# A change to a kernel

A Trainium2 kernel in raw Bass. Each change is traced through the code before it is run; then its result is given, and at the end why.

## The inputs

From the reference program:

~~~python
D_MODEL = 1024
BATCH = 1
SEQ = 512
DEPTH = 2
CHUNK = 128
RET_HEADS = 4
RET_QK_DIM = 128
RET_V_DIM = 256
RET_QK_WIDTH = RET_HEADS * RET_QK_DIM
RET_V_WIDTH = RET_HEADS * RET_V_DIM
GMLP_GROUPS = 4
GMLP_WIDTH = D_MODEL
GMLP_GROUP_DIM = GMLP_WIDTH // GMLP_GROUPS
POOL_WINDOWS = (2, 4, 8, 16)
POOL_GROUPS = 4
POOL_WIDTH = D_MODEL
POOL_GROUP_DIM = POOL_WIDTH // POOL_GROUPS
N_BRANCH = 3
BRANCH_WIDTH = D_MODEL
D_FF = 4 * D_MODEL
N_MOD = 6
ROPE_BASE = 10000.0
EPS = 1e-6
SPLITS = (RET_QK_WIDTH, RET_QK_WIDTH, RET_V_WIDTH, RET_V_WIDTH,
          GMLP_WIDTH, GMLP_WIDTH, POOL_WIDTH, N_BRANCH * D_MODEL)
D_IN = 2 * RET_QK_WIDTH + 2 * RET_V_WIDTH + 2 * GMLP_WIDTH + POOL_WIDTH + N_BRANCH * D_MODEL
N_A_LAYERS = DEPTH // 2
N_B_LAYERS = DEPTH - N_A_LAYERS
A_HEADS = 16
A_HEAD_DIM = D_MODEL // A_HEADS
A_QKV_WIDTH = 3 * A_HEADS * A_HEAD_DIM
Q_BLOCK = 128
B_GROUPS = ((128, 1), (512, 4), (2048, 16))
B_N_GROUPS = len(B_GROUPS)
B_HEADS_PER_GROUP = 8
def setup_inputs(seed=0):
    out = dict(first_inputs(seed))
    for name, value in second_inputs(seed + 1).items():
        if name != "x":
            out[name + "_2"] = value
    return out
def setup_inputs(seed=0):
    import zlib
    import numpy as np
    out = dict(_drawn_inputs(seed))
    spreads = {}
    factors = {'norm1': 4.821,
     'norm2': 3.449,
     'bs_gmlp': 2.72,
     'vnorm_gmlp': 8.0,
     'b_pool': 29.19,
     'kv_norm_g_2': 3.232,
     'ffn_conv_b_2': 2.869}
    for name, (base, spread) in spreads.items():
        noise = np.random.default_rng([zlib.crc32(name.encode()), seed]).standard_normal(out[name].shape)
        drawn = base * np.exp(spread * noise) if base else spread * noise
        out[name] = __import__('jax').numpy.asarray(drawn.astype(out[name].dtype))
    for name, factor in factors.items():
        out[name] = (out[name] * factor).astype(out[name].dtype)
    return out
~~~

## The kernel

This version passes the check below. Parts that the changes do not touch are left out, as marked.

~~~python
from contextlib import ExitStack, contextmanager
import numpy as np
import concourse.bass as bass
from concourse import mybir
F32 = mybir.dt.float32
F32R = mybir.dt.float32r
I32 = mybir.dt.int32
ACT = mybir.ActivationFunctionType
ALU = mybir.AluOpType
AX = mybir.AxisListType
P = 128
S = 512
D = 1024
KT = D // P
TT = S // P
LAYERS = 2
R_HEADS, R_V = 4, 256
A_HEADS = 16
FF2 = 2816
SLABS = (8, 8, 6)
EPS = 1e-6
NEG = -1e30
RING = 4
ADA_TICKS = ((0, 1), (2, 3, 4), (5, 6), (7,))
# ... lines 25 to 30 stand in the diff
FIRST_MOD = (8, 0, None, 9, 10, 2, 11, 3, 12, 4, 13, 5, 14, 6, 15, 7)
FIRST_SHIFT = tuple(n for n, m in enumerate(FIRST_MOD) if m is None)
SHIFT_BANK = (3,)
POOL_RESTS = 7
LAYER_TILES = N_ADA + 8 * 8 + 3 * 16 + 4 + 8 * 7
LAYER_BANKS = LAYER_TILES - N_ADA + 4
FFN2_TILES = 2 * sum(SLABS) + 8 * len(SLABS)
TILES = LAYERS * LAYER_TILES + (16 + 8 + 8 + FFN2_TILES) + (12 + 12 + 12 + 4 + FFN2_TILES)
# ... lines 39 to 53 left out
    def value(self, back=0):
        return self.n - back if self.off is None else self.off + (self.n - back)
    def next(self, k=1):
        self.n += k
        return self.value()
# ... lines 59 to 63 left out
def repeat(eng, trips, steps):
    saved = [(c, c.n, c.off, k) for c, k in steps.items()]
    with eng.Fori(0, trips) as i:
        for c, _, off, k in saved:
            c.off = i * k if off is None else off + i * k
        yield i
        for c, n, _, k in saved:
            assert c.n == n + k, f"a pass adds {c.n - n}, not {k}: {[x.n - m for x, m, _, _ in saved]}"
    for c, n, off, k in saved:
        c.n, c.off = n + k * trips, off
def build(nc, stream, first, xT, crow, pos, consts, decay, tables, ws, bs, vec2, wf, outT):
    with ExitStack() as ctx:
        def sb(name, shape, dt=F32):
            return ctx.enter_context(nc.sbuf_tensor(name, shape, dt))
        def sem(name):
            return ctx.enter_context(nc.semaphore(name))
        raw = sb("raw", [P, RING, TILE])
        hi = sb("hi", [P, RING, TILE], F32R)
        lo = sb("lo", [P, RING, TILE], F32R)
        x = sb("x", [P, KT, S])
        with nc.sbuf_tensor("hH", [P, KT, S], F32R) as hH, nc.sbuf_tensor("hL", [P, KT, S], F32R) as hL:
            pass
        hF = sb("hF", [P, 2 * KT * S])
        with nc.sbuf_tensor("yH", [P, KT, S], F32R) as yH, nc.sbuf_tensor("yL", [P, KT, S], F32R) as yL:
            pass
        yF = sb("yF", [P, 2 * KT * S])
        with nc.sbuf_tensor("halved", [P, 3 * KT, S], F32R) as halved:
            pass
        act3 = sb("act3", [P, 3 * KT, S])
        halfB, halfA, halfM = halved[:, KT:2 * KT], halved[:, 0:KT], halved[:, 2 * KT:3 * KT]
        A, B, M = act3[:, 0:KT], act3[:, KT:2 * KT], act3[:, 2 * KT:3 * KT]
        st = sb("st", [P, 4, S])
        with nc.sbuf_tensor("tabR", [P, 4, S], F32R) as tabR:
            pass
        tab = sb("tab", [P, 3072])
# ... lines 99 to 104 stand in the diff
        mod = sb("mod", [P, N_ADA])
        geff = sb("geff", [P, 8])
# ... lines 107 to 112 left out
        pb = ctx.enter_context(nc.psum_tensor("pb", [P, 8, S], F32))
        dec = tab[:, 0:2048].rearrange("p (h s) -> p h s", h=R_HEADS)
        cosT, sinT = tab[:, 2048:2560], tab[:, 2560:3072]
        dist, tri = tab[:, 2048:3072], tab[:, 2560:3072]
# ... lines 117 to 124 stand in the diff
        first_root, first_rows = tab[:, 0:S], tab[:, S:2 * S]
        Mf = act3[:, 2 * KT:3 * KT].rearrange("p k s -> p (k s)")
# ... lines 127 to 138 left out
        lower, upper = slice(0, 64), slice(64, P)
# ... lines 140 to 211 left out
        midH, midL = halved[:, KT:2 * KT], halved[:, 2 * KT:3 * KT]
        quarters = lambda a: a.rearrange("p a (b c) -> p (a b) c", b=2)
        KH, TH = (slice(0, 4), slice(4, KT)), (slice(0, S // 2), slice(S // 2, S))
# ... lines 215 to 218 left out
        tokL = [None, hL[:, KH[0], TH[1]]] + [quarters(halved[:, 4 * n - 6:4 * n - 4]) for n in range(2, 5)]
        e_at = lambda q, i=None: slice(12 + 6 * q, 15 + 6 * q) if i is None else 12 + 6 * q + i - 2
# ... lines 221 to 226 stand in the diff
        r_tok = stat[:, 8:12]
        mcol = sb("mcol", [P, 64])
        negc = sb("negc", [P, 64])
        landed = [sem(f"landed{s}") for s in range(RING)]
        first_in = [sem(f"first_in{n}") for n in range(N_FIRST)]
        shift_full = sem("shift_full")
        hi_ready = sem("hi_ready")
        lo_ready = sem("lo_ready")
        tile_done = sem("tile_done")
        half_full = sem("half_full")
        token_full = sem("token_full")
        bank_free = sem("bank_free")
# ... lines 239 to 284 left out
        s1_ready = sem("s1_ready")
        w_sums = sem("w_sums")
        e_hi = sem("e_hi")
        e_lo = sem("e_lo")
# ... lines 289 to 294 stand in the diff
        score_full = sem("score_full")
# ... lines 296 to 351 left out
        product = sem("product")
        product_hi = sem("product_hi")
# ... lines 354 to 365 left out
        def _(sp):
            freed = Count()
            def into_ring(n):
                sp.wait_ge(lo_ready, freed.next())
                sp.dma_start(raw[:, n % RING], stream[n]).then_inc(landed[n % RING], 16)
            def into_place(a, b):
                for m in range(a, b):
                    sp.dma_start(first_at(m), first[m]).then_inc(first_in[m], 16)
            sp.dma_start(cst[:, 0:C_ONES], consts[:, 0:C_ONES]).then_inc(setup_in, 16)
            sp.dma_start(scr[:, 0:S].bitcast(I32), pos).then_inc(pos_in, 16)
            for n in range(4):
                sp.dma_start(x[:, 2 * n:2 * n + 2], xT[:, 2 * n:2 * n + 2]).then_inc(x_in[n], 16)
# ... lines 378 to 386 left out
            sp.dma_start(cst[:, C_ONES:C_ALL], consts[:, C_ONES:C_ALL]).then_inc(fold_in, 16)
            early = 3 * RING
            for n in range(RING, early):
# ... lines 390 to 400 stand in the diff
                sp.dma_start(outT[:, n:n + size, c], act3[:, n:n + size, c]).then_inc(out_done, 16)
            sp.wait_ge(out_done, 16 * len(OUTS))
        @block.gpsimd
        def _(pool):
            banks, layers, vecs, sq, osq, osr, lr = Count(4), Count(), Count(), Count(), Count(), Count(), Count()
# ... lines 406 to 443 left out
            def token_sums(l):
# ... lines 445 to 452 left out
                pool.tensor_tensor(t_raw[2], t_raw[2], h_part(1, 0, 0), ALU.add)
# ... lines 454 to 466 stand in the diff
                pool.drain().then_inc(s1_ready, 1)
                pool.tensor_tensor(e2, a21, a11, ALU.subtract)
# ... lines 469 to 474 stand in the diff
                    pool.wait_ge(hi_ready, k + 1)
                    pool.tensor_tensor(lo[:, k], raw[:, k], hi[:, k].bitcast(F32), ALU.subtract)
                    pool.drain().then_inc(lo_ready, 1)
# ... lines 478 to 481 left out
            for l in range(LAYERS):
# ... lines 483 to 485 left out
                pool.dma_start(Mf[:, 3072:4096], crow.to_broadcast([P, D])).then_inc(c_row_in, 16)
# ... lines 487 to 510 left out
            pool.wait_ge(layer_done, 1 + LAYERS)
# ... lines 512 to 514 left out
            for p in range(A_HEADS // 2):
# ... lines 516 to 526 left out
                for hp in range(2):
                    late = summed_A(p, hp)[:, 2 * P:3 * P]
                    pool.tensor_tensor(late, late, probsA(p, hp, 3), ALU.add)
                pool.drain().then_inc(sT_summed, 1)
# ... lines 531 to 536 stand in the diff
            pool.wait_ge(bank_free, banks.next(12))
            for p in range(B_PAIRS):
# ... lines 539 to 551 left out
            for p in range(B_PAIRS):
                if p >= 2:
                    pool.wait_ge(b_total, p - 1)
                for u in (1, 2):
                    for hp in range(2):
                        pool.wait_ge(bT_exp, 2 * (4 * p + u) + hp + 1)
                        total = summed_B(p, hp)
                        if u == 1:
                            first, second = (yF[:, (2 * n + hp) * S:(2 * n + hp + 1) * S] for n in range(2))
                            pool.tensor_tensor(total, first, second, ALU.add)
                        else:
                            natural = total.rearrange("p (b r) -> p b r", r=4)
                            part = probs_B(u, hp).rearrange("p (r b) -> p b r", r=4)
                            pool.tensor_tensor(natural, natural, part, ALU.add)
                        pool.drain().then_inc(b_summed, 1)
                if p >= 2:
                    pool.wait_ge(b_y_hi, p - 1)
                    pool.tensor_tensor(yBL[:, p - 2], out_B(p - 2)[1], yBH[:, p - 2].bitcast(F32), ALU.subtract)
# ... lines 570 to 575 stand in the diff
            tiles, banks = Count(4), Count()
            h_k, y_k, half_k = Count(), Count(), Count()
# ... lines 578 to 586 left out
            def tile_T(s, aH, aL, ks=KT, ready=None, ada=False, between={}):
                pe.wait_ge(lo_ready, tiles.next(5 if ada and s == 3 else 1))
                pe.wait_ge(bank_free, banks.next())
# ... lines 590 to 620 left out
            def tiles_T(n, aH, aL, ready, ks=KT, peel=False, ada=False, between={}):
                if peel:
                    first_T(aH, aL, ready, ks, between)
                    n -= RING
                    ready = None
                with repeat(pe, n // RING, {tiles: RING + 4 * ada, banks: RING}):
                    for s in range(RING):
                        tile_T(s, aH, aL, ks, ready if s == 0 else None, ada)
# ... lines 629 to 913 left out
            for l in range(LAYERS):
# ... lines 915 to 1022 left out
                if l < LAYERS - 1:
                    for n in range(6):
                        tile_T(n % RING, yH, yL, ready=None if n else (y_ready, y_k.value()))
                    last_tiles_halved(yH, yL)
# ... lines 1027 to 1033 stand in the diff
                    if j == 0:
# ... lines 1035 to 1041 stand in the diff
                    else:
                        tiles_T(8, midH, midL, (y_ready, y_k.value()), ks=n, peel=True)
                    y_k.next(n)
# ... lines 1045 to 1183 left out
                if p + 1 < A_HEADS // 2:
                    sums_A(p)
# ... lines 1186 to 1192 stand in the diff
            pe.wait_ge(r_turned, 1)
            for t in range(TT):
# ... lines 1195 to 1199 left out
            def row_item(p, c):
# ... lines 1201 to 1205 left out
                ks = slice((c - 1) * P, (c + 1) * P) if c else qs
# ... lines 1207 to 1299 left out
            for k in range(3):
                pe.wait_ge(y_ready, y_k.value() + k + 1)
                for s in range(2):
                    if k == 0:
                        pe.wait_ge(lo_ready, tiles.next())
                        pe.wait_ge(bank_free, banks.next(2))
                    for e in range(2):
                        slice_B(s, e, k)
            pe.wait_ge(y_ready, y_k.value() + 4)
# ... lines 1309 to 1313 left out
            for s in range(2, RING):
                pe.wait_ge(lo_ready, tiles.next())
                for e in range(2):
# ... lines 1317 to 1323 stand in the diff
        def _(act):
            split, done, stf = Count(), Count(4), Count()
            land = [Count() for _ in range(RING)]
# ... lines 1327 to 1329 left out
            def tick(s, static=None, ada=False):
                s = (s + AHEAD) % RING
                if static is not None and static + AHEAD >= TILES:
                    return
                at_land = land[s].next(16)
                if ada:
                    return
                act.wait_ge(landed[s], at_land)
                act.wait_ge(tile_done, split.next())
                act.activation(hi[:, s], raw[:, s], ACT.Copy).then_inc(hi_ready, 1)
# ... lines 1340 to 1350 left out
            def tiles_T(n, drain, uses_st=True, last=False, peel=False, ada=False, x_steps={}):
                def body(i, first=False):
                    for s in range(RING):
                        t = None if not last else TILES - RING * (n // RING - i) + s
                        if ada:
                            for j in ADA_TICKS[s]:
                                tick(j, ada=j < RING)
                        elif s or not first:
                            tick(s, t)
                        act.wait_ge(tile_done, done.next())
                        drain(i, s)
                if peel:
                    body(0, True)
                    bodies(n // RING - 1, {**({stf: RING} if uses_st else {}), **x_steps}, lambda i: body(i + 1))
                    return
                bodies(n // RING, {**({stf: RING} if uses_st else {}), **x_steps, **(dict(ada_ring) if ada else {})},
                       body, last)
# ... lines 1368 to 1562 left out
                def drain(i, s):
                    to_st(s, func=ACT.Identity if s % 2 else ACT.Sigmoid)
                tiles_T(16, drain, ada=ada)
            of, means, oa = Count(1), Count(), Count()
            for l in range(LAYERS):
                def drain_to(first, func):
                    def drain(i, s):
                        act.activation(act3[:, at(i * RING + s + first), :], pb[:, s:s + 1], func
                                       ).then_inc(bank_free, 1)
                    return drain
                def drain_tok(first, func):
                    def drain(i, t):
                        act.activation(act3[:, bass.ds(i + first + 2 * t, 1), :], pb[:, t:t + 1], func
                                       ).then_inc(bank_free, 1)
# ... lines 1577 to 1620 left out
                tiles_T(8, drain_to(0, ACT.Gelu_apprx_tanh), uses_st=False, ada=True)
                for n in range(KT):
                    s = n % RING
                    tick(s)
                    act.wait_ge(tile_done, done.next())
                    act.wait_ge(y_ready, l * 56 + (8 + n + 1))
                    act.activation(A[:, n], pb[:, s], ACT.Copy).then_inc(bank_free, 1)
                pairs()
                for g in range(4):
                    tick(g)
                    act.wait_ge(tile_done, done.next())
# ... lines 1632 to 1642 left out
                    to_x_halved(mod[:, 0:8])
                else:
# ... lines 1645 to 1654 stand in the diff
                        act.activation(A[:, s], A[:, s], ACT.Silu).then_inc(gated, 1)
                    if j:
                        tick(0)
# ... lines 1658 to 1679 stand in the diff
                for n in range(8):
                    s = n % RING
# ... lines 1682 to 1685 left out
                    act.activation(halved[:, first + n], st[:, s], ACT.Copy).then_inc(qk_hi, 1)
            split_hi(0)
            act.wait_ge(f_full, 1)
            act.activation(zT[0:32], pb[0:32, 4], ACT.Copy).then_inc(zT_ready, 1)
# ... lines 1690 to 1697 left out
            for g in range(2):
                for s in range(RING):
                    tick(s)
                if g:
                    act.wait_ge(max_full, 1)
                    for a in (0, 64):
                        act.activation(mRow[a:a + 16], pb[0:16, 7], ACT.Copy, scale=-1.0).then_inc(max_row, 1)
# ... lines 1705 to 1833 left out
        def _(dve):
# ... lines 1835 to 1851 left out
            def tick(s, static=None, ada=None, width=TILE):
                s = (s + AHEAD) % RING
                if static is not None and static + AHEAD >= TILES:
                    return
                at_land = land[s].next(16)
                if ada is not None:
                    dve.wait_ge(landed[s], at_land)
                    ada_sum(s, ada)
                    return
                dve.wait_ge(hi_ready, split.next())
                dve.tensor_tensor(lo[:, s, 0:width], raw[:, s, 0:width], hi[:, s, 0:width].bitcast(F32), ALU.subtract
                                  ).then_inc(lo_ready, 1)
# ... lines 1864 to 2034 left out
            def add_to_x(n, last=False, gate=None, final=False, peel=False):
                def add(i, s):
                    k = at(i * RING + s)
                    if gate is None:
                        dve.tensor_tensor(x[:, k], pb[:, s:s + 1], x[:, k], ALU.add).then_inc(bank_free, 1)
                    else:
                        dve.scalar_tensor_tensor(x[:, k], pb[:, s:s + 1], mod[:, at(i * RING + s + gate)], x[:, k],
                                                 ALU.mult, ALU.add).then_inc(bank_free, 1)
                    ins = dve.drain()
                    if final:
                        ins.then_inc(x_added, 1)
                tiles_T(n, add, last=last, peel=peel, from_bank=True)
# ... lines 2047 to 2240 left out
            for l in range(LAYERS):
# ... lines 2242 to 2406 left out
                else:
                    dve.wait_ge(vec_in, 16)
                    dve.tensor_tensor(gain2[:], v2[:, W_FIN1:W_FIN1 + 8], v2[:, W_MIX:W_MIX + 8], ALU.mult)
                    dve.drain().then_inc(gain_ready, 1)
# ... lines 2411 to 2416 stand in the diff
                dve.drain()
                dve.scalar_tensor_tensor(rows, root_sq, 1.5, rows, ALU.add, ALU.mult)
# ... lines 2419 to 2446 stand in the diff
                        dve.wait_ge(c_ready, cr.next())
                        dve.scalar_tensor_tensor(c[:, 1:S], u[:, 0:S - 1], w[1], c[:, 1:S], ALU.mult, ALU.add)
                        dve.drain()
                        dve.scalar_tensor_tensor(c[:, 2:S], u[:, 0:S - 2], w[0], c[:, 2:S], ALU.mult, ALU.add)
# ... lines 2451 to 2462 stand in the diff
            dve.drain()
            dve.tensor_tensor(wfHL[:, :, 16:32], w3, wfHL[:, :, 0:16].bitcast(F32), ALU.subtract)
# ... lines 2465 to 2480 left out
            def tiles_split(scale, hi_at, dst):
# ... lines 2482 to 2484 left out
                for n in range(8):
# ... lines 2486 to 2488 left out
                    drained.next()
# ... lines 2490 to 2723 left out
def tiles_t(w):
    k, c = w.shape
    t = w.reshape(k // P, P, c // P, P).transpose(2, 1, 0, 3).reshape(c // P, P, k)
    return np.pad(t, ((0, 0), (0, 0), (0, TILE - k))) if k < TILE else t
# ... lines 2728 to 2737 left out
def kernel(**inputs):
# ... lines 2739 to 2743 left out
    for l in range(LAYERS):
# ... lines 2745 to 2749 left out
        own, late = ada[l], ada[(l + 1) % LAYERS]
        parts += [tiles_t(q), tiles_t(k), tiles_n(v), tiles_t(g),
# ... lines 2752 to 2754 left out
                  tiles_t(a["w_out"][l])]
        for n in range(4):
# ... lines 2757 to 2765 stand in the diff
    wkv = a["w_kv_2"]
    wo = tiles_t(a["b_w_out_2"][0])[:, :, 0:512].reshape(4, 2, P, 512).transpose(0, 2, 1, 3).reshape(4, P, TILE)
    parts += [tiles_t(a["b_w_q_2"][0]), tiles_t(wkv[:, 0:1536]), tiles_n(wkv[:, 1536:3072]), wo, *conv_ffn(1)]
    stream = np.concatenate(parts)
    late = iter(tiles_t(a["w_ada"][0][:, 0:D])[list(FIRST_ON_PE)])
    first = np.stack([next(late) if m is None else ada[0][m] for m in FIRST_MOD])
# ... lines 2772 to 2780 left out
    data = {
# ... lines 2782 to 2786 left out
        "ws": np.ascontiguousarray(a["ws_gmlp"].transpose(0, 3, 1, 2).reshape(LAYERS, P, 512)),
        "bs": a["bs_gmlp"].reshape(LAYERS, 512),
# ... lines 2789 to 2795 stand in the diff
    r = run_bass_kernel_spmd(nc, [data], core_ids=[0])
    return np.ascontiguousarray(r.results[0]["outT"].transpose(1, 0, 2).reshape(D, S).T)[None]
~~~

## The check

Each version is built for the chip and then run in the instruction-level simulator with its race detector on. The run must end, and the outputs must be finite and agree with the reference within bounds. A version can fail by a data race, a semaphore race, a deadlock, NaN or inf, wrong values, a read of memory that it has not written, or a refusal by the build. The simulator fills memory that was never written with NaN and refuses most reads of bytes that still belong to an earlier tile.

## Change 1, to the kernel above

~~~diff
--- before.py
+++ after.py
@@ -25,6 +25,8 @@
 AHEAD = RING - 1
 TILE = KT * P
 FAST_SLABS, FAST_GROUPS = (1, 2, 3), 4
+FAST_1 = 2 * len(FAST_SLABS) * FAST_GROUPS
+FAST_DOWN = (0, 1)
 N_ADA = 6 * D // P
 N_FIRST = 16
 FIRST_ON_PE = (1,)
@@ -99,6 +101,9 @@
         with nc.sbuf_tensor("scrR", [P, 1280], F32R) as scrR:
             pass
         scr = sb("scr", [P, 1280])
+        with nc.sbuf_tensor("extR", [P, 6, S], F32R) as extR:
+            pass
+        ext = sb("ext", [P, 6, S])
         cst = sb("cst", [P, C_ALL])
         v1 = cst[:, C_VEC:C_VEC + LAYERS * V_ALL]
         v2 = sb("v2", [P, W_ALL])
@@ -117,8 +122,8 @@
         wsT = scr[:, 0:512].rearrange("p (g t) -> p g t", g=4)
         bsb = scr[:, 512:1024].rearrange("p (g t) -> p g t", g=4)
         ident, fold = cst[:, C_ID:C_ID + P], cst[:, C_FOLD:C_FOLD + 16]
-        zT = tab[:, 0:S]
-        rows = tab[:, S:2 * S]
+        zT = tab[:, S:2 * S]
+        rows = tab[:, 0:S]
         ones, causal = cst[:, C_ONES:C_ONES + P], cst[:, C_CAUSAL:C_CAUSAL + P]
         edge = cst[:, C_EDGE:C_EDGE + 64].rearrange("p (g t) -> p g t", g=4)
         epsc, mean_col = cst[:, C_EPS:C_EPS + 1], cst[:, C_MEAN:C_MEAN + 1]
@@ -221,6 +226,20 @@
         eH_at = lambda q, i=None: slice(15 + 6 * q, 18 + 6 * q) if i is None else 15 + 6 * q + i - 2
         kept = lambda q, i: st[:].rearrange("p a s -> p (a s)")[:, (4 * q + i) * 256:(4 * q + i + 1) * 256]
         fast_at = lambda l, j, g: (l * len(FAST_SLABS) + j - 1) * FAST_GROUPS + g
+        flat_hF = hF[:].rearrange("p (i k t) -> p i k t", i=8, k=4)
+        d_tokens = [a[:].rearrange("p k s -> p (k s)").rearrange("p (i k t) -> p i k t", i=4, k=4) for a in (hH, hL)]
+        d_raw = lambda i, k: flat_hF[:, 3 + i, k]
+        d_tokH = lambda i: d_tokens[0][:, i - 1]
+        d_tokL = lambda i: d_tokens[1][:, i - 1]
+        d_sum = lambda q: act3[:, 4:7] if q else ext[:, 0:3]
+        d_sumL = lambda q: halved[:, 4:7] if q else extR[:, 0:3]
+        d_sumH = lambda q: tabR[:, 1:4] if q else extR[:, 3:6]
+        d_even = act3[:, 7]
+        d_at = lambda layer, j, g: FAST_1 + (layer * len(FAST_DOWN) + j) * FAST_GROUPS + g
+        d_slab = lambda layer, j: layer * len(FAST_DOWN) + j
+        d_tile = lambda layer, j: (LAYERS * LAYER_TILES + 32 + layer * (FFN2_TILES + 40)
+                                   + sum(2 * n + KT for n in SLABS[:j]) + 2 * SLABS[j])
+        d_product = lambda layer, j: layer * (sum(SLABS) - 1) + sum(SLABS[:j])
         gain2 = sb("gain2", [P, 8])
         stat2 = sb("stat2", [P, 16])
         r_first, r_resid = stat2[:, 0:4], stat2[:, 8:12]
@@ -289,6 +308,11 @@
         p_full = sem("p_full")
         p_kept = sem("p_kept")
         d_ready = sem("d_ready")
+        m_sums = sem("m_sums")
+        m_last = sem("m_last")
+        m_hi = sem("m_hi")
+        m_lo = sem("m_lo")
+        x_part = sem("x_part")
         hidden_hi = sem("hidden_hi")
         y_ready = sem("y_ready")
         rope_ready = sem("rope_ready")
@@ -390,11 +414,23 @@
                 into_ring(n)
                 if n == early - 4:
                     sp.dma_start(tab[:, 0:2048], decay).then_inc(dec_in, 16)
-            with repeat(sp, (TILES - early) // RING, {freed: RING}) as i:
-                for s in range(RING):
-                    sp.wait_ge(lo_ready, freed.next())
-                    sp.dma_start(raw[:, s], stream[bass.ds(i * RING + (early + s), 1)].rearrange("a p c -> (a p) c")
-                                 ).then_inc(landed[s], 16)
+            def into_ring_from(a, b):
+                with repeat(sp, (b - a) // RING, {freed: RING}) as i:
+                    for s in range(RING):
+                        sp.wait_ge(lo_ready, freed.next())
+                        sp.dma_start(raw[:, s], stream[bass.ds(i * RING + (a + s), 1)].rearrange("a p c -> (a p) c")
+                                     ).then_inc(landed[s], 16)
+            loaded = early
+            for layer in range(LAYERS):
+                for j in FAST_DOWN:
+                    n = d_tile(layer, j) + RING
+                    into_ring_from(loaded, n)
+                    for g in range(FAST_GROUPS):
+                        sp.wait_ge(w_sums, d_at(layer, j, g) + 1)
+                        into_ring(n + 2 * g)
+                        into_ring(n + 2 * g + 1)
+                    loaded = n + KT
+            into_ring_from(loaded, TILES)
             for half, n, size in OUTS:
                 c = HALF[half]
                 sp.wait_ge(out_ready, KT * half + n + size)
@@ -454,13 +490,20 @@
                 pool.drain().then_inc(t_sums, 1)
             def weight_sums(l, j, g):
                 n, q = (l + 1) * LAYER_TILES - 64 + 16 * j + 2 * g, g % 2
-                s0, s1 = 2 * q, 2 * q + 1
+                at = fast_at(l, j, g)
+                four_sums(n, [act3[:, e_at(q, i)] for i in (2, 3, 4)], 5 * (at - 1) if at >= 2 else None)
+            def down_sums(layer, j, g):
+                e, at = d_sum(g % 2), d_at(layer, j, g)
+                four_sums(d_tile(layer, j) + 2 * g, [e[:, i] for i in range(3)],
+                          5 * (at - 1) + (2 if g == 2 else 0))
+            def four_sums(n, sums, unread):
+                s0, s1 = n % RING, n % RING + 1
                 a11, a12, a21, a22 = raw[:, s0, 0:S], raw[:, s0, S:2 * S], raw[:, s1, 0:S], raw[:, s1, S:2 * S]
-                e2, e3, e4 = (act3[:, e_at(q, i)] for i in (2, 3, 4))
+                e2, e3, e4 = sums
                 pool.wait_ge(landed[s0], 16 * (n // RING + 1))
                 pool.wait_ge(landed[s1], 16 * (n // RING + 1))
-                if fast_at(l, j, g) >= 2:
-                    pool.wait_ge(p_full, 5 * (fast_at(l, j, g) - 1))
+                if unread is not None:
+                    pool.wait_ge(p_full, unread)
                 pool.tensor_tensor(e3, a11, a21, ALU.subtract)
                 pool.drain()
                 pool.tensor_tensor(a21, a21, a22, ALU.add)
@@ -469,6 +512,30 @@
                 pool.drain()
                 pool.tensor_tensor(e4, a12, e2, ALU.subtract)
                 pool.drain().then_inc(w_sums, 1)
+            def middle_sums(layer):
+                for j in FAST_DOWN:
+                    made = d_product(layer, j)
+                    for k in range(4):
+                        b1, b2 = d_even, A[:, 2]
+                        t1, t2, t3, t4 = (d_raw(i, k) for i in (1, 2, 3, 4))
+                        if k == 2:
+                            down_sums(layer, j, 0)
+                        if k == 3:
+                            down_sums(layer, j, 1)
+                        pool.wait_ge(product, made + 2 * k + 1)
+                        pool.tensor_tensor(t1, b1[:, TH[1]], b1[:, TH[0]], ALU.subtract)
+                        if k == 3:
+                            pool.drain().then_inc(m_sums, 1)
+                            break
+                        pool.wait_ge(product, made + 2 * k + 2)
+                        pool.tensor_tensor(t3, b2[:, TH[1]], b1[:, TH[1]], ALU.subtract)
+                        pool.drain()
+                        pool.tensor_tensor(t2, t3, b1[:, TH[0]], ALU.add)
+                        pool.drain()
+                        pool.tensor_tensor(t4, b2[:, TH[0]], t2, ALU.subtract)
+                        pool.drain().then_inc(m_sums, 1)
+                    down_sums(layer, j, 2)
+                    down_sums(layer, j, 3)
             sq.next(KT)
             for k in range(POOL_RESTS):
                 if k < RING:
@@ -531,6 +598,7 @@
             pool.wait_ge(y_ready, 56 * LAYERS + 8)
             pool.dma_start(dist, tables[:, 0:2 * S]).then_inc(dist_in, 16)
             sum_all(split=True)
+            middle_sums(0)
             sum_all()
             banks.next(24 + 8 + FFN2_TILES + 12)
             pool.wait_ge(dist_in, 16)
@@ -570,6 +638,7 @@
                     pool.drain().then_inc(y_ready, 1)
             banks.next(12)
             sum_all(split=True)
+            middle_sums(1)
             sum_last()
         @block.tensor
         def _(pe):
@@ -1027,7 +1096,82 @@
                 else:
                     tiles_T(8, yH, yL, (y_ready, y_k.value()))
                 y_k.next(8)
-            def conv_ffn(mean_at, last=False):
+            def down_group(layer, j, g, y0):
+                q, at = g % 2, d_at(layer, j, g)
+                p0, p1, t_all = d_at(layer, j, 0), d_at(layer, j, 1), 5 * (d_slab(layer, j) + 1)
+                upper, other_sum, one_sum, lower_sum = (pb[:, b, 0:256] for b in (2 * q, 2 * q + 1, 4 + 2 * q, 5 + 2 * q))
+                s0, s1 = 2 * q, 2 * q + 1
+                own = lambda s, k: [w[:, s, k * S:(k + 1) * S] for w in (hi, lo)]
+                summed_w = lambda i: (d_sumH(q)[:, i - 2], d_sumL(q)[:, i - 2])
+                middle = lambda k, t: (midH[:, k::2, TH[t]], midL[:, k::2, TH[t]])
+                token = lambda i: (d_tokH(i), d_tokL(i))
+                def product_of(out, weights, tokens, first=True, ks=range(4), rest=False):
+                    (wH, wL), (aH, aL) = weights, tokens
+                    for k in ks:
+                        w = slice(k * P, (k + 1) * P)
+                        for n, (wP, aP) in enumerate(((wH, aH), (wH, aL), (wL, aH))):
+                            ins = pe.matmul(out, wP[:, w], aP[:, k], start=first and k == n == 0, stop=k == 3 and n == 2,
+                                            skip_group_check=not first and not rest)
+                    return ins
+                early, late = range(3), (3,)
+                def begin():
+                    pe.wait_ge(lo_ready, tiles.next())
+                    pe.wait_ge(bank_free, banks.next(2))
+                    if g == 0:
+                        pe.wait_ge(y_ready, y0 + 7)
+                    product_of(one_sum, own(s0, 0), middle(0, 0)).then_inc(p_full, 1)
+                def with_own_sum():
+                    pe.wait_ge(lo_ready, tiles.next())
+                    if g == 0:
+                        pe.wait_ge(m_lo, t_all - 1)
+                    product_of(other_sum, own(s1, 0), token(1)).then_inc(p_full, 1)
+                def lead():
+                    begin()
+                    with_own_sum()
+                    product_of(upper, own(s0, 1), middle(1, 0), ks=early)
+                    product_of(lower_sum, own(s1, 1), token(4), ks=early)
+                def follow():
+                    ks = range(4)
+                    pe.wait_ge(e_lo, at + 1)
+                    if g == 0:
+                        pe.wait_ge(x_part, 3 * (p0 - FAST_1) + 1)
+                        product_of(one_sum, summed_w(2), token(2), False, early)
+                        pe.wait_ge(y_ready, y0 + KT)
+                        ks = late
+                    product_of(upper, own(s0, 1), middle(1, 0), False, late, True).then_inc(tile_done, 1)
+                    pe.wait_ge(m_lo, t_all)
+                    product_of(lower_sum, own(s1, 1), token(4), False, late, True).then_inc(tile_done, 1)
+                    pe.wait_ge(x_part, 3 * (p0 - FAST_1) + (3 if g else 1))
+                    product_of(one_sum, summed_w(2), token(2), False, ks).then_inc(p_full, 1)
+                    pe.wait_ge(x_part, 3 * (p0 - FAST_1) + (4 if g else 2))
+                    product_of(other_sum, summed_w(4), middle(1, 1), False).then_inc(p_full, 1)
+                    pe.wait_ge(x_part, 3 * (p0 - FAST_1) + (6 if g else 5))
+                    product_of(one_sum, summed_w(3), token(3), False).then_inc(p_full, 1)
+                def whole():
+                    begin()
+                    product_of(upper, own(s0, 1), middle(1, 0)).then_inc(tile_done, 1)
+                    with_own_sum()
+                    if g == 2:
+                        product_of(lower_sum, own(s1, 1), token(4)).then_inc(tile_done, 1)
+                    pe.wait_ge(e_lo, at + 1)
+                    pe.wait_ge(x_part, 3 * (at - FAST_1) + 1)
+                    product_of(one_sum, summed_w(2), token(2), False).then_inc(p_full, 1)
+                    if g == 3:
+                        product_of(lower_sum, own(s1, 1), token(4)).then_inc(tile_done, 1)
+                    pe.wait_ge(x_part, 3 * (at - FAST_1) + 2)
+                    product_of(other_sum, summed_w(4), middle(1, 1), False).then_inc(p_full, 1)
+                    pe.wait_ge(x_part, 3 * (at - FAST_1) + 3)
+                    product_of(one_sum, summed_w(3), token(3), False).then_inc(p_full, 1)
+                return lead, follow, whole
+            def fast_down(layer, j, y0):
+                (lead0, follow0, _), (lead1, follow1, _) = (down_group(layer, j, g, y0) for g in (0, 1))
+                lead0()
+                lead1()
+                follow0()
+                follow1()
+                for g in (2, 3):
+                    down_group(layer, j, g, y0)[2]()
+            def conv_ffn(layer, mean_at, last=False):
                 h0 = h_k.value()
                 h_k.next(8)
                 for j, n in enumerate(SLABS):
@@ -1035,7 +1179,9 @@
                         tiles_T(2 * n, yH, yL, (h_ready, h0), peel=True, between={mean_at: late_mean})
                     else:
                         tiles_T(2 * n, yH, yL, None)
-                    if last and j == len(SLABS) - 1:
+                    if j in FAST_DOWN:
+                        fast_down(layer, j, y_k.value())
+                    elif last:
                         first_T(midH, midL, (y_ready, y_k.value()), n)
                         tile_T(0, midH, midL, n)
                         final_tiles(midH, midL, n)
@@ -1186,7 +1332,7 @@
             y_base = [y_k.value()]
             tiles_T(8, hH, hL, (y_ready, y_base[0]), peel=True, between={2: lambda: sums_A(A_HEADS // 2 - 1)})
             y_k.next(8)
-            conv_ffn(4)
+            conv_ffn(0, 4)
             h0 = h_k.value()
             h_k.next(8)
             tiles_T(12, hH, hL, (h_ready, h0), peel=True, between={4: late_sums, 7: late_spread})
@@ -1317,7 +1463,7 @@
                     for k in range(4):
                         ins = slice_B(s, e, k)
                 ins.then_inc(tile_done, 1)
-            conv_ffn(5, last=True)
+            conv_ffn(1, 5, last=True)
             final_mean(1)
             assert tiles.n == TILES + 4, (tiles.n, TILES)
         @block.scalar
@@ -1645,10 +1791,27 @@
                     act.wait_ge(gain_ready, 1)
                     late_tiles(to_late(hH, gain2, double=True))
             cv, us, pr = Count(), Count(), Count()
+            def down_hi(layer, j, g, part):
+                s = 2 * (g % 2) + part
+                act.wait_ge(landed[s], land[s].next(16))
+                if part:
+                    act.wait_ge(s1_ready, d_at(layer, j, g) + 1)
+                act.wait_ge(tile_done, split.next())
+                act.activation(hi[:, s], raw[:, s], ACT.Copy).then_inc(hi_ready, 1)
+            def down_sum_hi(layer, j, g):
+                act.wait_ge(w_sums, d_at(layer, j, g) + 1)
+                act.activation(d_sumH(g % 2), d_sum(g % 2), ACT.Copy).then_inc(e_hi, 1)
+            def middle_hi(k, i, to):
+                act.activation(d_tokens[0][:, i:to, k], flat_hF[:, 4 + i:4 + to, k], ACT.Copy).then_inc(m_hi, 1)
             def conv_ffn(layer):
                 wide_rows()
                 first = 0
                 for j, n in enumerate(SLABS):
+                    fast, slab = j in FAST_DOWN, d_slab(layer, j)
+                    def product_rounded(m):
+                        act.wait_ge(product, pr.next())
+                        act.activation(midH[:, m], d_even if fast and m % 2 == 0 else A[:, 2 * m % RING], ACT.Copy
+                                       ).then_inc(product_hi, 1)
                     def gate(m):
                         s = 2 * m % RING + 1
                         act.wait_ge(conv_done, cv.next())
@@ -1658,22 +1821,45 @@
                     for i in range(2 * n):
                         s, m = i % RING, i // 2
                         done.next()
-                        if i + 1 < 2 * n:
+                        if fast and i >= 2 * n - RING:
+                            if i < 2 * n - 1:
+                                down_hi(layer, j, (i - 2 * n + RING) // 2, i % 2)
+                            if i in (2 * n - 3, 2 * n - 2):
+                                down_sum_hi(layer, j, i - 2 * n + 3)
+                        elif i + 1 < 2 * n:
                             tick((i + 1) % RING)
                         if i % 2 == 0 and m:
                             gate(m - 1)
+                        if fast and i % 4 == 2 and m >= 3:
+                            act.wait_ge(m_sums, 4 * slab + (m - 1) // 2)
                         ch = first + m + i % 2 * (FF2 // P)
                         w, b = (v2[:, a + layer * k * UP + ch:a + layer * k * UP + ch + 1] for a, k in (
                             (W_CW + 2 * UP, 3), (W_CB, 1)))
                         act.wait_ge(u_ready, us.next())
                         act.activation(A[:, s], st[:, s], ACT.Identity, scale=w, bias=b).then_inc(c_ready, 1)
                         if i % 2 == 0 and m:
-                            act.wait_ge(product, pr.next())
-                            act.activation(midH[:, m - 1], A[:, 2 * (m - 1) % RING], ACT.Copy).then_inc(product_hi, 1)
+                            product_rounded(m - 1)
+                        if fast and i % 4 == 1 and m:
+                            act.wait_ge(m_sums, 4 * slab + m // 2)
+                            middle_hi(m // 2 - 1, 0, 4)
+                        if fast and i == 2 * n - 2:
+                            act.wait_ge(m_sums, 4 * slab + 4)
+                            middle_hi(3, 0, 1)
+                        if fast and i == 2 * n - 1:
+                            down_hi(layer, j, 1, 1)
                     gate(n - 1)
                     first += n
-                    if j < len(SLABS) - 1:
-                        tiles_T(8, lambda i, s: None, uses_st=False)
+                    if fast:
+                        product_rounded(n - 1)
+                        act.wait_ge(m_last, slab + 1)
+                        middle_hi(3, 1, 4)
+                        for g in (2, 3):
+                            down_hi(layer, j, g, 0)
+                            down_hi(layer, j, g, 1)
+                            down_sum_hi(layer, j, g)
+                        done.next(KT)
+                        for s in (1, 2, 3):
+                            tick(s)
             late_rows(double=True)
             ts = Count()
             def split_hi(first):
@@ -2411,6 +2597,91 @@
                     late_tiles(lambda k: late_rest(k, hH, hL, gain2), gate=40)
                     dve.sem_inc(layer_done, 1)
             gt, cr, ph = Count(), Count(), Count()
+            def down_lo(layer, j, g, part):
+                s = 2 * (g % 2) + part
+                land[s].next(16)
+                dve.wait_ge(hi_ready, split.next())
+                dve.tensor_tensor(lo[:, s], raw[:, s], hi[:, s].bitcast(F32), ALU.subtract).then_inc(lo_ready, 1)
+            def down_sum_lo(layer, j, g):
+                dve.wait_ge(e_hi, d_at(layer, j, g) + 1)
+                dve.tensor_tensor(d_sumL(g % 2), d_sum(g % 2), d_sumH(g % 2).bitcast(F32), ALU.subtract).then_inc(e_lo, 1)
+            def middle_lo(k, i, to, event):
+                dve.wait_ge(m_hi, event)
+                dve.tensor_tensor(d_tokens[1][:, i:to, k], flat_hF[:, 4 + i:4 + to, k],
+                                  d_tokens[0][:, i:to, k].bitcast(F32), ALU.subtract).then_inc(m_lo, 1)
+            def x_adds(layer, j, g):
+                q = g % 2
+                x0, x1 = x[:, 2 * g], x[:, 2 * g + 1]
+                X, Y, Z = pb[:, 4 + 2 * q, 0:256], pb[:, 2 * q + 1, 0:256], pb[:, 5 + 2 * q, 0:256]
+                p = 5 * (d_at(layer, j, 0) if g < 2 else d_at(layer, j, g))
+                first, other, second, mixed, last = ((1, 2, 5, 6, 7), (3, 4, 8, 9, 10))[g] if g < 2 else (1, 2, 3, 4, 5)
+                def one_of():
+                    dve.wait_ge(p_full, p + first)
+                    dve.tensor_tensor(x0[:, TH[0]], X, x0[:, TH[0]], ALU.add).then_inc(x_part, 1)
+                def other_of():
+                    dve.wait_ge(p_full, p + other)
+                    dve.tensor_tensor(x1[:, TH[1]], Y, x1[:, TH[1]], ALU.add).then_inc(x_part, 1)
+                def two_of():
+                    dve.wait_ge(p_full, p + second)
+                    dve.tensor_tensor(x0[:, TH[1]], X, x0[:, TH[1]], ALU.add).then_inc(x_part, 1)
+                def lower_of():
+                    dve.wait_ge(tile_done, done.next(2))
+                    dve.tensor_tensor(x1[:, TH[0]], Z, x1[:, TH[0]], ALU.add)
+                def upper_of():
+                    dve.drain()
+                    dve.wait_ge(p_full, p + mixed)
+                    both = x0.rearrange("p (t s) -> p t s", t=2)
+                    dve.tensor_tensor(both, pb[:, 2 * q:2 * q + 2, 0:256], both, ALU.add)
+                def last_of():
+                    dve.drain()
+                    dve.wait_ge(p_full, p + last)
+                    both = x1.rearrange("p (t s) -> p t s", t=2)
+                    dve.tensor_tensor(both, bass.AP(X.tensor, X.offset, [X.ap[0], (0, 2), (1, 256)]), both, ALU.add
+                                      ).then_inc(bank_free, 2)
+                    drained.next(2)
+                return one_of, other_of, two_of, lower_of, upper_of, last_of
+            def fast_down(layer, j, finish):
+                one0, other0, two0, lower0, upper0, last0 = x_adds(layer, j, 0)
+                one1, other1, two1, lower1, upper1, last1 = x_adds(layer, j, 1)
+                one0()
+                other0()
+                down_lo(layer, j, 1, 1)
+                finish()
+                one1()
+                other1()
+                middle_lo(3, 1, 4, 5 * (d_slab(layer, j) + 1))
+                down_sum_lo(layer, j, 1)
+                two0()
+                lower0()
+                down_lo(layer, j, 2, 0)
+                upper0()
+                last0()
+                two1()
+                lower1()
+                upper1()
+                down_lo(layer, j, 2, 1)
+                last1()
+                one, other, two, lower, upper, last = x_adds(layer, j, 2)
+                one()
+                down_lo(layer, j, 3, 0)
+                other()
+                down_sum_lo(layer, j, 2)
+                lower()
+                two()
+                down_lo(layer, j, 3, 1)
+                upper()
+                last()
+                one, other, two, lower, upper, last = x_adds(layer, j, 3)
+                one()
+                down_sum_lo(layer, j, 3)
+                tick(1)
+                other()
+                two()
+                tick(2)
+                lower()
+                upper()
+                tick(3)
+                last()
             def conv_ffn(layer):
                 dve.wait_ge(rooted, roots.next())
                 dve.scalar_tensor_tensor(root_sq, pb[:, 5], -0.5 * EPS, root_sq, ALU.add, ALU.mult)
@@ -2419,28 +2690,44 @@
                 dve.drain()
                 first = 0
                 for j, n in enumerate(SLABS):
+                    fast, slab = j in FAST_DOWN, d_slab(layer, j)
+                    def product_at(m):
+                        return d_even if fast and m % 2 == 0 else A[:, 2 * m % RING]
                     def multiplied(m):
                         s = 2 * m % RING
                         dve.wait_ge(gated, gt.next())
-                        dve.tensor_tensor(A[:, s], A[:, s], A[:, s + 1], ALU.mult)
+                        if fast and m % 2 == 0 and m:
+                            dve.wait_ge(m_sums, 4 * slab + m // 2)
+                        dve.tensor_tensor(product_at(m), A[:, s], A[:, s + 1], ALU.mult)
+                    def remainder(m):
+                        dve.wait_ge(product_hi, ph.next())
+                        dve.tensor_tensor(midL[:, m], product_at(m), midH[:, m].bitcast(F32), ALU.subtract)
+                        dve.drain().then_inc(y_ready, 1)
                     if j:
                         tick(0)
                     for i in range(2 * n):
                         s, m = i % RING, i // 2
+                        if fast and i == 2 * n - 1:
+                            remainder(m - 1)
+                            middle_lo(3, 0, 1, 5 * slab + 4)
                         drained.next()
                         dve.wait_ge(tile_done, done.next())
                         dve.tensor_tensor(st[:, s], pb[:, s], rows, ALU.mult).then_inc(bank_free, 1)
                         dve.drain().then_inc(u_ready, 1)
-                        if i + 1 < 2 * n:
+                        if fast and i >= 2 * n - RING:
+                            if i < 2 * n - 1:
+                                down_lo(layer, j, (i - 2 * n + RING) // 2, i % 2)
+                            if i == 2 * n - 2:
+                                down_sum_lo(layer, j, 0)
+                        elif i + 1 < 2 * n:
                             tick((i + 1) % RING)
                         if i % 2 == 0 and m:
                             multiplied(m - 1)
                             dve.drain().then_inc(product, 1)
-                        if i % 2 and m:
-                            dve.wait_ge(product_hi, ph.next())
-                            dve.tensor_tensor(midL[:, m - 1], A[:, 2 * (m - 1) % RING], midH[:, m - 1].bitcast(F32),
-                                              ALU.subtract)
-                            dve.drain().then_inc(y_ready, 1)
+                        if i % 2 and m and not (fast and i == 2 * n - 1):
+                            remainder(m - 1)
+                        if fast and i % 4 == 2 and m >= 3:
+                            middle_lo(m // 2 - 1, 0, 4, 5 * slab + m // 2)
                         ch = first + m + i % 2 * (FF2 // P)
                         w = [v2[:, a:a + 1] for a in (W_CW + (layer * 3 + k) * UP + ch for k in range(2))]
                         u, c = st[:, s], A[:, s]
@@ -2451,12 +2738,25 @@
                         ins = dve.drain()
                         if i % 2:
                             ins.then_inc(conv_done, 1)
+                    first += n
+                    def finish():
+                        multiplied(n - 1)
+                        dve.drain().then_inc(product, 1)
+                        b1, b2 = d_even, A[:, 2]
+                        _, t2, t3, t4 = (d_raw(k, 3) for k in (1, 2, 3, 4))
+                        dve.tensor_tensor(t3, b2[:, TH[1]], b1[:, TH[1]], ALU.subtract)
+                        dve.drain()
+                        dve.tensor_tensor(t2, t3, b1[:, TH[0]], ALU.add)
+                        dve.drain()
+                        dve.tensor_tensor(t4, b2[:, TH[0]], t2, ALU.subtract)
+                        dve.drain().then_inc(m_last, 1)
+                        remainder(n - 1)
+                    if fast:
+                        fast_down(layer, j, finish)
+                        continue
                     multiplied(n - 1)
                     dve.drain()
                     halves(A[:, 2 * (n - 1) % RING], midH[:, n - 1], midL[:, n - 1])
-                    first += n
-                    if j < len(SLABS) - 1:
-                        add_to_x(8)
             dve.wait_ge(tab_in, 32)
             w3 = wfraw.rearrange("p (k n) -> p k n", k=KT)
             dve.tensor_copy(wfHL[:, :, 0:16], w3)
@@ -2757,9 +3057,12 @@
             parts += [tiles_t(a["w_ff1"][l][:, D * n:D * (n + 1)]), tiles_t(a["w_ff2"][l][D * n:D * (n + 1)])]
     def conv_ffn(l):
         up, down, at = tiles_t(a["ffn_w_up_2"][l]), a["ffn_w_down_2"][l], 0
-        for n in SLABS:
+        for j, n in enumerate(SLABS):
             yield pairs_of(up[at:at + n], up[at + UP // 2:at + UP // 2 + n])
-            yield tiles_t(down[at * P:(at + n) * P])
+            d = down[at * P:(at + n) * P]
+            if j in FAST_DOWN:
+                d = d.reshape(n // 2, 2, P, D).transpose(1, 0, 2, 3).reshape(n * P, D)
+            yield tiles_t(d)
             at += n
     w = a["a_w_in_2"][0]
     parts += [tiles_t(w[:, 0:2048]), tiles_n(w[:, 2048:3072]), tiles_t(a["a_w_out_2"][0]), *conv_ffn(0)]
@@ -2789,7 +3092,7 @@
         "vec2": vec2,
         "wf": np.ascontiguousarray(w[:, 3072:].reshape(KT, P, 16).transpose(1, 0, 2).reshape(P, 128)),
     }
-    nc = bacc.Bacc("TRN2", target_bir_lowering=False, num_devices=1)
+    nc = bacc.Bacc("TRN2", target_bir_lowering=False, num_devices=1, dynamic_dma_scratch_size=4096)
     args = [nc.dram_tensor(n, v.shape, mybir.dt.from_np(v.dtype), kind="ExternalInput").ap() for n, v in data.items()]
     out = nc.dram_tensor("outT", (P, KT, S), F32, kind="ExternalOutput").ap()
     build(nc, *args, out)
~~~

### Trace

1. The diff in order.
   - Constants FAST_1 = 2·3·4 = 24 and FAST_DOWN = (0, 1).
   - New `extR`/`ext`, [P,6,512].
   - `zT` and `rows` swap places in `tab`.
   - Views over hF, hH, hL, act3, halved, tabR and ext, and index helpers.
   - Semaphores m_sums, m_last, m_hi, m_lo, x_part.
   - SP: the ring loads split, with `w_sums` gates.
   - Pool: `four_sums`, `down_sums`, `middle_sums`, and two calls.
   - PE: `down_group`, `fast_down`, banks 0-7, p_full, tile_done.
   - ACT and DVE: hi/lo for down tiles, sums and tokens; `x_adds`; products in `d_even`.
   - Host: down rows reordered; scratch size 4096.

2. Space. `ext` adds 6·512·4 = 12288 bytes per partition. The Trainium skill gives the DMA descriptor scratch as 16 KiB; 4096 leaves 12288 bytes more. The change is net zero. The Pool DMAs printed are row copies over 128 partitions, with few descriptors per engine.

3. Stream indices. LAYER_TILES = 48+64+48+4+56 = 220 and FFN2_TILES = 44+24 = 68. `d_tile` gives 440+32+16 = 488, then 512, 596, 620; TILES = 648. SP runs 12..491 in the loop, then 492..499 singly, and continues at 500. All boundaries are multiples of 4. Tile 492+2g replaces tile 488+2g in its slot, after `w_sums` d_at+1 (25 for the first) and `lo_ready`. The readers of raw are covered.

4. Does the algebra hold? Pool makes e3 = A11−A21, S1 in a21, e2 = S1−A11, e4 = A12−e2. Tokens: t1 = B12−B11, t3 = B22−B12, t2 = t3+B11, t4 = B21−t2. `one_sum` holds P1, then P1+S2T2, then adds S3T3. `other_sum` holds S1T1, then adds S4B22. `upper` is A12B21; `lower_sum` is A22·t4, already carrying the minus sign. x0 gets P1 and P2 in the first half, and U2+P5+P3 in the second. x1 gets t4's product and U3, then P5 and U3. That is the Winograd form. The host puts even K tiles first, matching `midH[:, k::2]`. The values agree.

5. Are in-place sums overwritten while PE reads? `d_sumL(0)` shares ext[0:3] with `d_sum(0)`. p_full in a slab, base 120: lead0 gives 1,2; lead1 3,4; follow0 5,6,7; follow1 8,9,10; g2 11-15; g3 16-20. Pool waits for g=2: 5·25+2 = 127, the end of follow0. For g=3: 130, the end of follow1. Next slab g=0: 135, the end of g2; g=1: 140. Each of these waits names the last reader.

6. ACT/DVE ticks, n = 8. At i = 12, 13, 14 `down_hi` takes (0,0), (0,1), (1,0); at i = 15 it takes (1,1). After the loop come (2,0) to (3,1), then ticks 1,2,3 fill slots 0,1,2, and `if j: tick(0)` fills slot 3. DVE takes lo in the same order. PE takes 8 `tiles.next()` and 8 bank counts per slab; `bank_free` rises 2 per group. tile_done comes in tile order: 488, 489, 490, 491 and on, each on the last matmul that reads its slot.

7. Could Pool and ACT block each other? `down_sums(0)` stands at k = 2, after product 4 (i = 8). It needs tiles 16 and 17, loadable after lo of tiles 12 and 13 (i = 8, 9). ACT needs its s1_ready at i = 13. `down_sums(1)` follows product 6 (i = 12) and needs tiles 18 and 19, freed by i = 11; ACT needs it at i = 14. Product 7 comes from DVE at i = 14 after ACT's `gate(6)`, which precedes ACT's wait for m_sums 4. This closes without a cycle.

8. Token events. m_hi reaches 1, 2, 3 at i = 5, 9, 13, 4 at i = 14, and 5 after m_last. m_lo reaches 1, 2, 3 at i = 6, 10, 14, 4 at the start of i = 15, and 5 in `fast_down`. PE wants t_all−1 = 4 for token 1 (all four k), for the early k of token 4 and, in follow0, for the early k of token 2, and 5 for the rest. `y0 + 7` comes from `remainder(6)` at i = 15, and early odd k are m = 1,3,5. In slab 1 the offsets are 5·slab and 4·slab, and `made` is 8; layer 1 starts at 21 = 8+8+5 products.

9. Could DVE's sequence stall? one0 and other0 need only lead0, whose tiles have lo at i = 12, 13. down_lo(1,1) follows ACT's i = 15. finish() needs gate(7), then product_rounded(7). lead1 needs lo 18 and 19, both done before one1 and other1. two0 needs e_lo g0 (i = 14), y0+8 and m_lo 5, all before it. down_lo(2,1) needs s1_ready g2, so p_full 127, which last0 already awaited. For g3, down_sum_lo and tick(1) come before other(), but PE's p+2 does not depend on them; tick(3) needs tile_done of g3's upper, which precedes any x_part wait. No cycle appears.

10. PSUM. The Trainium skill makes any two engines on one bank and quadrant a collision, and a first matmul clears a whole bank's bits. Each of the four accumulators has its own bank. DVE reads bank 4 in one0; PE returns there only after x_part +1. x_part order is one0, other0, one1, other1, two0, two1: follow0 waits 1, 2, 5 and follow1 waits 3, 4, 6; `whole` waits 1, 2, 3. Group 2 reenters banks 0, 1, 4, 5 after bank_free from last0, DVE's last read. Slab 1's up tiles 0, 1 wait on group 2 likewise. Bank 5's root read precedes the slab loop on DVE.

11. Product buffers. DVE writes `d_even` at m = 2 after m_sums 1, which ends Pool's reading of pair 0; remainder(0) at i = 3 has passed. ACT rewrites A[:,2] at i = 6 after m_sums 1 and u_ready for i = 6, so after remainder(1). On entry to slab 1, DVE's own reads and the m_hi 4 wait cover m = 0. DVE's finish writes t2 to t4 of k = 3, Pool only t1.

12. Does hF still hold something? The up product reads yH/yL, and the hH matmuls before it precede the first `product` on the in-order PE. The second slab's Pool writes follow product 9, behind slab 0's matmuls. x writes: `upper_of` and `last_of` drain before rereading the same x rows, as the Vector page demands for same-engine reads.

13. `d_sumH(1)` covers tab columns 512..2047. `rows` is now 0..511, and dist starts at 2048, so neither is hit; `zT` is written before conv_ffn(0) and is dead in conv_ffn(0) and conv_ffn(1). Other names in `tab` may lie in left-out lines.

14. Ranking. No fault was found. The riskiest access is Pool's refill of ext[0:3] for g = 2 over lo that PE reads, closed by `(2 if g == 2 else 0)` giving 127. Residual doubt lies in left-out owners of `tab` and in the group checks around split products. The forecast is a pass.

Verdict before the run: it passes the check (chance of passing: 77 in 100).

### Result

The version passed the check. It also gave the right result on a Trainium2 chip.

## Why change 1 passed

A near version failed with a data race:

~~~text
RaceCondition: Single-core race (core 0)
READ(x) without proper synchronization with prior op WRITE(x) which is DVE instruction #2056, but this READ is only synchronized with DVE instructions through #2054.
Prior Instruction I-24066 : DVE TensorTensor wait:S[p_full]>=125 out=[dt.float32@x_set+256:[[4096, 128], [1, 256]]] in=[dt.float32@pb_set+2048:[[4096, 128], [1, 256]], dt.float32@x_set+256:[[4096, 128], [1, 256]]] op=AluOpType.add  update:S[x_part]++1
Current Instruction I-24072 : DVE TensorTensor wait:S[p_full]>=126 out=[dt.float32@x_set:[[4096, 128], [1, 512]]] in=[dt.float32@pb_set:[[4096, 128], [512, 2], [1, 256]], dt.float32@x_set:[[4096, 128], [1, 512]]] op=AluOpType.add 
~~~

From that version to this one:

~~~diff
--- before.py
+++ after.py
@@ -2629,8 +2629,10 @@
                     dve.tensor_tensor(x1[:, TH[0]], Z, x1[:, TH[0]], ALU.add)
                 def upper_of():
+                    dve.drain()
                     dve.wait_ge(p_full, p + mixed)
                     both = x0.rearrange("p (t s) -> p t s", t=2)
                     dve.tensor_tensor(both, pb[:, 2 * q:2 * q + 2, 0:256], both, ALU.add)
                 def last_of():
+                    dve.drain()
                     dve.wait_ge(p_full, p + last)
                     both = x1.rearrange("p (t s) -> p t s", t=2)
~~~

The place most easily broken is the same-engine hand-over inside `x_adds`. `one_of` and `two_of` write the two halves of `x0`, and `upper_of` then reads the whole of `x0` on the same engine; `lower_of` and `other_of` write `x1`, and `last_of` reads it.

The line that keeps it right is `dve.drain()` at the head of `upper_of`; `last_of` has one too. The near version lacks both. Its message names I-24066, which writes the second half of x's first row at `p_full` 125; that is `two_of` of group 0 (120 + 5). I-24072 reads that row at 126, `upper_of` (120 + 6). It reports the read as synchronized with DVE only through #2054, while the write is #2056.

The `p_full` wait between them does not help. PE's 126 follows `x_part` 2, raised by `other_of`, and so says nothing about `two_of`, which raises `x_part` to 5.

The rule comes from the message: program order on that engine does not order a read after a write, and the check wants a drain or a wait that covers that write. Two other DVE ops, those of `lower0` and `down_lo(layer, j, 2, 0)`, stand between `two0` and `upper0` and did not satisfy it, although the Trainium skill's VectorE page reports that one intervening op removed the stale read on the chip. The drain in `last_of` stands before the read of `x1` in the same way, but the drain in `upper_of`, which follows `other_of` and `lower_of` in every group, already covers those writes; no run shows it missing alone.

The trace in hindsight. The forecast was right. Step 12 decided it: "`upper_of` and `last_of` drain before rereading the same x rows" is the line the near version lacks. Its "as the Vector page demands" goes too far: that page reports one intervening op as enough, and two stand between `two0` and `upper0`; it is the race detector that demands the drain.

Step 9 holds at "two0 needs e_lo g0 (i = 14)": DVE's `down_sum_lo` at i = 14 raises `e_lo`, and PE awaits it as `at + 1`, 25 in the first slab, before the product that `two0` reads.

Step 6 holds at "`bank_free` rises 2 per group": the one increment of 2 is in `last_of`.

Step 13 rested on left-out owners of `tab`, and step 14 on the group checks; the pass settles both for this run. Step 2's descriptor room is settled by the pass and the chip result.

To carry over. When a change adds several VectorE updates of one buffer in sequence, check that a drain or a wait that covers the earlier write stands before each later read; a wait on another engine's counter covers it only if that counter follows that write.
